# A change to a kernel

A Trainium2 kernel in raw Bass. Each change is traced through the code before it is run; then its result is given, and at the end why.

## The inputs

From the reference program:

~~~python
D_MODEL = 1024
BATCH = 1
SEQ = 512
DEPTH = 2
GRID_W = 64
CTX_LEN = 256
HEAD_DIM = 64
A_HEADS = 8
A_KV_HEADS = 2
B_HEADS = 8
Q_BLOCK = 128
NA_ROWS_MAX = 8
NA_COLS = 16
ROPE_THETA = 10000.0
GLA_HEADS = 4
GLA_DK = D_MODEL // 2
GLA_DV = D_MODEL
GLA_GATE_RANK = 16
GLA_GATE_NORM = 16.0
GLA_CHUNK = 64
N_EXPERTS = 16
EC_CAPACITY = 2
EXPERT_FF = 1024
N_EVEN = (DEPTH + 1) // 2
N_ODD = DEPTH // 2
ATTN_SIZES = (A_HEADS * HEAD_DIM, A_KV_HEADS * HEAD_DIM, A_KV_HEADS * HEAD_DIM, B_HEADS * HEAD_DIM, B_HEADS * HEAD_DIM, B_HEADS * HEAD_DIM)
ATTN_HEADS = (A_HEADS, A_KV_HEADS, A_KV_HEADS, B_HEADS, B_HEADS, B_HEADS)
ATTN_IN = A_HEADS * HEAD_DIM + 2 * A_KV_HEADS * HEAD_DIM + 3 * B_HEADS * HEAD_DIM
ATTN_MIX = (A_HEADS + B_HEADS) * HEAD_DIM
GLA_SIZES = (GLA_DK, GLA_DK, GLA_DV, GLA_DV, GLA_GATE_RANK, GLA_GATE_RANK)
GLA_IN = 2 * GLA_DK + 2 * GLA_DV + 2 * GLA_GATE_RANK
EPS = 1e-6
kernel_name = 'hybrid_gqa_natten_gla_ecmoe_prefix'
~~~

The reference program's inputs, by name, type and shape:

~~~text
x: float32 [1, 512, 1024]
c: float32 [1, 1024]
ctx: float32 [1, 256, 1024]
c_ctx: float32 [1024]
ada_w: float32 [2, 1024, 6144]
ada_b: float32 [2, 6144]
norm1_g: float32 [2, 1024]
norm2_g: float32 [2, 1024]
attn_w_in: float32 [1, 1024, 2304]
attn_w_out: float32 [1, 1024, 1024]
a_q_norm: float32 [1, 64]
a_k_norm: float32 [1, 64]
b_q_norm: float32 [1, 64]
b_k_norm: float32 [1, 64]
na_rpb: float32 [1, 8, 15, 31]
gla_w_in: float32 [1, 1024, 3104]
gla_gk_w_f: float32 [1, 16, 512]
gla_gk_b_f: float32 [1, 512]
gla_gk_w_b: float32 [1, 16, 512]
gla_gk_b_b: float32 [1, 512]
gla_o_norm: float32 [1, 256]
gla_w_out: float32 [1, 1024, 1024]
moe_router: float32 [2, 1024, 16]
moe_w_gate: float32 [2, 16, 1024, 1024]
moe_w_up: float32 [2, 16, 1024, 1024]
moe_w_down: float32 [2, 16, 1024, 1024]
~~~

## The kernel

This version passes the check below. Parts that the changes do not touch are left out, as marked.

~~~python
from collections import namedtuple
from contextlib import ExitStack
import numpy as np
import concourse.bass as bass
from concourse import mybir
F32R = mybir.dt.float32r
WBUF = 3
F32 = mybir.dt.float32
U32 = mybir.dt.uint32
I32 = mybir.dt.int32
ALU = mybir.AluOpType
ACT = mybir.ActivationFunctionType
# ... lines 13 to 15 left out
P = 128
D = 1024
KD = D // P
LAT, CTX = 512, 256
TOK = LAT + CTX
LT, CT = LAT // P, CTX // P
TT = LT + CT
# ... lines 23 to 33 left out
BW = 512
SLOTS = 6
SLOT = 4096
NSH = DR - 1
C_ID, C_ROPE, C_MASKF, C_MASKB, C_RESET = 0, 128, 128 + LT * 128, 256 + LT * 128, 384 + LT * 128
# ... lines 39 to 61 left out
def build(nc, A, out, stop=None):
    ctx = ExitStack()
    with ctx:
        def sb(name, shape, dt=F32):
            return ctx.enter_context(nc.sbuf_tensor(name, shape, dt))
        def sem(name):
            return ctx.enter_context(nc.semaphore(name))
        H = sb("H", [P, TT, D])
        RING = sb("RING", [P, SLOTS, SLOT])
        CONST = sb("CONST", [P, C_ALL])
        VCOL = sb("VCOL", [P, 2, 88])
        SC = sb("SC", [P, KD, 2])
        SCT = sb("SCT", [P, 2, KD, 2])
        MCOL = sb("MCOL", [P, 2, 48, 2])
# ... lines 76 to 83 left out
        STAT = sb("STAT", [P, 320])
        PS = ctx.enter_context(nc.psum_tensor("PS", [P, 8 * BW], F32))
        def bank(b, n=1):
            return PS[:, b * BW:(b + n) * BW]
        ident = CONST[:, C_ID:C_ID + P]
# ... lines 89 to 92 left out
        passed = sem("passed")
# ... lines 94 to 101 left out
        place, filled = {}, [0] * SLOTS
# ... lines 103 to 105 left out
        slot_full = [sem(f"slot_full{s}") for s in range(SLOTS)]
        slot_free = [sem(f"slot_free{s}") for s in range(SLOTS)]
        consts_loaded, small_loaded = sem("consts_loaded"), sem("small_loaded")
        engine_done = {k: sem(f"phase_done_{k}") for k in ("pe", "dve", "act", "pool")}
        def slot(name, k=KD):
            return RING[:, place[name][0], :].rearrange("p (k n) -> p k n", k=k)
        def wait_full(eng, name):
            s, n = place[name]
            eng.wait_ge(slot_full[s], 16 * (n + 1))
# ... lines 115 to 135 left out
        def free(name):
            return slot_free[place[name][0]]
# ... lines 138 to 141 left out
        def end(eng, me):
            eng.drain().then_inc(engine_done[me], 1)
        h_loaded = sem("h_loaded")
        bias_copied = sem("bias_copied")
        bias_loaded = sem("bias_loaded")
        bias_masked = sem("bias_masked")
        vec_loaded = sem("vec_loaded")
# ... lines 149 to 155 stand in the diff
            ins.then_inc(dve_step, 1)
            nc.vector.wait_ge(dve_step, steps["dve"])
        def act_after(ins):
            steps["act"] += 1
            ins.then_inc(act_step, 1)
            nc.scalar.wait_ge(act_step, steps["act"])
        def pool_after(ins):
            steps["pool"] += 1
            ins.then_inc(pool_step, 1)
            nc.gpsimd.wait_ge(pool_step, steps["pool"])
        def group(tag, *names):
            return named(**{n: sem(f"{n}_{tag}") for n in names})
        def uses(sems, counts):
            sems = sems._asdict()
            out, before = [], {k: 0 for k in sems}
            for c in counts:
# ... lines 172 to 178 stand in the diff
                  stored1=8 * t * w) for t, w in ((TT, 0), (TT, 1), (TT, 0), (LT, 1))])))
        prj = group("prj", "product", "squares", "inverse", "rstd", "v_out", "scaled", "stage",
                    "turned", "evac")
        att = group("att", "scores", "biased", "negmax", "probs", "normal", "turned", "evac_act",
                    "evac_dve", "mixed", "evac_mix")
        outp = uses(group("out", "gate_turned", "gate_act", "product", "added"),
                    [dict(gate_turned=1, gate_act=1, product=t, added=t) for t in (TT, LT)])
        routing = ("logits", "shifted", "exps", "aff", "turned", "packed", "routed", "gate_turned", "gate_act")
        rt = uses(group("route", *routing), [dict.fromkeys(routing, 1)] * 2)
        once = ("silu", "hidden", "h_turned", "routes", "idx_next", "ht_high", "ht_low", "y_act", "y_dve")
        ahead = ("x_turned", "xt_act", "xt_dve", "xt_high", "xt_low")
        moe = uses(group("moe", "zeroed", "gathered", "scattered", "readback0", "readback1", "added", *once, *ahead,
# ... lines 191 to 193 left out
        gp = group("gp", "product", "evac_act", "z_out", "gate_x", "gate_abs", "gate_exp", "gate_ln", "cum", "raw")
        gs = group("gs", "e_pos", "e_neg", "diff", "e_diff", "qdec", "kinv", "kst", "kturned", "kst_out",
                   "s0", "s0_out", "a_done", "a_out", "upd", "state", "o_done", "o_out")
        mg = group("mg", "squares", "inverse", "rstd", "scaled", "turned", "evac")
        block = ctx.enter_context(nc.Block())
        wout_a2 = sem("wout_a2")
        wz_loaded = sem("wz_loaded")
        acc_cleared = [sem(f"moe_sum_cleared{l}") for l in range(2)]
# ... lines 202 to 205 left out
        with ExitStack() as shared:
            UT = shared.enter_context(nc.sbuf_tensor("UT", [P, KD, TOK], F32))
            XR = shared.enter_context(nc.sbuf_tensor("XR", [P, 9984], F32))
        WSPLIT = sb("WSPLIT", [P, WBUF, 2, D], F32R)
        sb("XR_below", [P, 9984 - 4 * KD * NPAD])
        XSPLIT = sb("XSPLIT", [P, 2, KD, NPAD], F32R)
        HSPLIT = sb("HSPLIT", [P, 2, KD, NPAD], F32R)
        def xr(at, *shape):
            n = int(np.prod(shape))
            assert at + n <= 9984
            v = XR[:, at:at + n]
# ... lines 217 to 228 stand in the diff
        def qk(j, n=1):
            return QK_A[:, j:j + n] if j < 5 else QK_B[:, j - 5:j - 5 + n]
        BIAS = RING[:, 0:2, :].rearrange("p s n -> p (s n)")[:, 0:B_H * NSH * GRID_W]
        BIAS_N = B_H * NSH * GRID_W // BW
        PROB = xr(3840, 3, TOK)
        PROBT = xr(3840 + 3 * TOK, 2, TOK)
        SQ = xr(3840, 2, BW)
        STAGE = xr(3840 + 1024, 2, BW)
        ROT = xr(3840 + 2048, BW)
        STAGE2 = xr(3840 + 2560, 2, BW)
# ... lines 239 to 244 left out
        GV = ring012[:, 0:TT * D].rearrange("p (t n) -> p t n", t=TT)
        OG = ring012[:, TT * D:(TT + LT) * D].rearrange("p (t n) -> p t n", t=LT)
        GQ = ring012[:, (TT + LT) * D:].rearrange("p (j n) -> p j n", j=G_H)
        GK = xr(0, G_H, TOK)
        CUM = [xr(3072, G_H, TOK), xr(6144, G_H, TOK)]
        GLN, ZT = MROW[:, 0, 0:TOK], MROW[0:48, 1, 0:TOK]
        GO = UT[:, :, :].rearrange("p k t -> p (k t)")[:, 0:LT * D].rearrange("p (t n) -> p t n", t=LT)
        OT = RING[:, 4, :].rearrange("p (k t) -> p k t", k=KD)
        gates = [(d, j) for d in range(2) for j in range(G_H)]
        def lane(d):
            r = RING[:, 3 + d, :]
            return named(QZ=r[:, 0:1024], TMP=r[:, 1024:1792], KI=r[:, 1792:2304], KS=r[:, 2304:3072],
                         AT=r[:, 3072:3584], S=r[:, 3584:4096].rearrange("p (b e) -> p b e", b=2),
                         DEC=STAT[:, 80 + 8 * d:88 + 8 * d],
# ... lines 259 to 265 left out
        def by_slice(row):
            return row.rearrange("p (x k) -> p k x", k=KD)
        MSR = STAT[:, 0:16]
        PH = STAT[:, 16:64]
        SM = STAT[:, 64:80]
        xhat = xr(0, TT, D)
# ... lines 272 to 278 stand in the diff
                    sp.wait_ge(slot_free[s], n)
                sp.dma_start(slot(name) if dst is None else dst, src).then_inc(slot_full[s], 16)
            def load_ada(l, c):
                load(("ada", l, c), A["ada_w"][l].rearrange("(p k) n -> p k n", p=P)[:, :, c * BW:(c + 1) * BW])
            def after_phase(n):
                for done in engine_done.values():
                    sp.wait_ge(done, n)
            def load_experts(l, ready):
                w3 = [A[w][l].rearrange("e (p k) n -> p e k n", p=P)
                      for w in ("moe_w_gate", "moe_w_up", "moe_w_down")]
                def half_matrix(s, e):
                    return w3[s // 2][:, bass.ds(e, 1) if not isinstance(e, int) else slice(e, e + 1),
                                      4 * (s % 2):4 * (s % 2) + 4, :].rearrange("p e k n -> p (e k) n")
                for s, wait in ready:
                    wait()
                    sp.wait_ge(slot_free[s], place[("moe", l, 0, s)][1])
                    sp.dma_start(RING[:, s, :].rearrange("p (k n) -> p k n", k=4), half_matrix(s, 0)).then_inc(slot_full[s], 16)
                def refill(slots, e):
                    for s in slots:
                        sp.wait_ge(slot_free[s], e + place[("moe", l, 0, s)][1])
                        sp.dma_start(RING[:, s, :].rearrange("p (k n) -> p k n", k=4), half_matrix(s, e)
                                     ).then_inc(slot_full[s], 16)
                refill(range(4), 1)
                with sp.Fori(2, E) as e:
                    refill(range(4), e)
                    refill(range(4, 6), e - 1)
                refill(range(4, 6), E - 1)
            def load_win(c):
                lo, hi = c * BW, min((c + 1) * BW, ATTN_IN)
                load(("win", c), A["attn_w_in"][0].rearrange("(p k) n -> p k n", p=P)[:, :, lo:hi],
# ... lines 309 to 314 stand in the diff
            for c in (0, 1):
                load_win(c)
            for i, c in enumerate(range(4, 12)):
                load_ada(0, c)
                if i in (1, 3, 5):
                    load_win(2 + i // 2)
            load_ada(1, 0)
            after_phase(3)
            sp.wait_ge(bias_copied, 48)
            for half in range(2):
                for h in range(B_H):
                    src = bass.AP(RPB.tensor, 96 + h * DR * DC + (1 - half) * DC + NA_COLS - GRID_W,
# ... lines 327 to 333 stand in the diff
            for a, arrived in enumerate((slot_full[place[("wout", 0, 0)][0]], wout_a2)):
# ... lines 335 to 341 stand in the diff
            load_experts(0, [(s, {0: lambda: sp.wait_ge(att.biased, B_H * LT),
                                  3: lambda: after_phase(4)}.get(s, lambda: None)) for s in (0, 1, 3, 4, 2, 5)])
            w = A["gla_w_in"][0].rearrange("(p k) n -> p k n", p=P)
            for c in range(6):
                load(("gla", c), w[:, :, c * BW:(c + 1) * BW])
            after_phase(11)
            for h in range(2):
                load(("wout", 1, h), A["gla_w_out"][0][h * 512:(h + 1) * 512, :].rearrange("(k p) n -> p k n", p=P),
                     slot(("wout", 1, h), 4))
            load_experts(1, [(s, {0: lambda: after_phase(12),
                                  4: lambda: after_phase(13)}.get(s, lambda: None)) for s in (0, 1, 2, 5, 3, 4)])
            after_phase(15)
            sp.dma_start(out.rearrange("(t p) d -> p t d", p=P), H[:, 0:LT, :]).then_inc(out_stored, 16)
            sp.wait_ge(out_stored, 16)
        @block.tensor
# ... lines 357 to 379 stand in the diff
                def logits(t):
                    pe.wait_ge(s.evac_act, s.n.evac_act + t + 1)
                    pe.wait_ge(s.evac_dve, s.n.evac_dve + t + 1)
                    for k in range(KD):
                        last = mm(bank(4)[:, t * E:(t + 1) * E], UT[:, k, t * P:(t + 1) * P], RW[:, l, k, :],
                                  start=(k == 0), stop=(k == KD - 1))
                    if t == tiles - 1:
                        last.then_inc(rt[l].logits, 1)
                for t in range(tiles):
# ... lines 389 to 392 left out
                    for k in range(KD):
                        last = nc.tensor.transpose(bank(2 * (t % 2) + k // 4)[:, (k % 4) * P:(k % 4 + 1) * P],
                                                   xhat[:, t, k::KD], ident)
                    last.then_inc(s.turned, 1)
# ... lines 397 to 400 left out
            def gate_rows(s, l, vec, b0):
                for w in range(2):
                    for k in range(KD):
                        last = mm(bank(b0 + 2 * w + k // 4)[:, (k % 4) * P:(k % 4 + 1) * P],
                                  MCOL[:, l, vec * KD + k, w:w + 1].to_broadcast([P, P]), ident, start=True, stop=True)
                last.then_inc(s.gate_turned, 1)
            def out_projection(l, tiles, MIXT):
# ... lines 408 to 413 left out
                for t in range(tiles):
# ... lines 415 to 421 left out
                    last.then_inc(s.product, 1)
                pe.drain().then_inc(free(("wout", l, 0)), 1)
                pe.drain().then_inc(free(("wout", l, 1)), 1)
            def route(l, tiles):
# ... lines 426 to 430 left out
                last.then_inc(s.turned, 1)
# ... lines 432 to 438 left out
            def experts(l):
# ... lines 440 to 446 left out
                def product(e, i, sl, k, first, out, X):
                    if k == 3:
                        pe.wait_ge(slot_free[sl], place[("moe", l, 0, sl)][1] + 1 + (e if sl < 4 else e - 1))
                    else:
                        pe.wait_ge(s.low, s.n.low + parts_done(e, i))
                    w, kk = WSPLIT[:, buffer_of(e, i)], (sl % 2) * 4 + k
# ... lines 453 to 457 left out
                def step(e):
                    first, final = isinstance(e, int) and e == 0, isinstance(e, int) and e == E
                    for i, sl, k, _ in slices(e):
# ... lines 461 to 473 left out
                        product(e, i, sl, k, first, (0, 2, 4)[sl // 2], XSPLIT if sl < 4 else HSPLIT)
# ... lines 475 to 481 left out
                turn_rows(XG, s.x_turned)
                pe.wait_ge(s.padded, s.n.padded + 1)
                step(0)
                step(1)
                with pe.Fori(2, E) as e:
                    step(e)
# ... lines 488 to 495 stand in the diff
            norm_turn(0, 0, TT)
            end(pe, "pe")
            begin(pe, "pe", 2)
            units = [(c, t) for c in range(5) for t in range(TT)]
            def turn_heads(u):
                c, t = units[u]
# ... lines 502 to 507 left out
                for cols in ((0, 1, 2, 3), (0, 2, 3), (0, 1, 2, 3), (0, 1))[c]:
                    last = nc.tensor.transpose(bank(4 + u % 2)[:, cols * P:(cols + 1) * P],
                                               src[:, cols * P:(cols + 1) * P], ident)
                last.then_inc(prj.turned, 1)
            for u, (c, t) in enumerate(units):
                w = min(BW, ATTN_IN - c * BW)
# ... lines 514 to 518 left out
                for k in range(KD):
                    last = mm(bank(u % 4)[:, 0:w], UT[:, k, t * P:(t + 1) * P], slot(("win", c))[:, k, 0:w],
                              start=(k == 0), stop=(k == KD - 1))
                last.then_inc(prj.product, 1)
                if t == TT - 1:
                    pe.drain().then_inc(free(("win", c)), 1)
# ... lines 525 to 529 left out
            def attend(first, N):
                for i in range(first, N + 3):
                    if i < N:
# ... lines 533 to 540 left out
                        mm(bank(b0 + 1)[:, 0:CTX], q, key[:, LAT:TOK], start=True, stop=True).then_inc(att.scores, 1)
                        ada((3, i))
                    j = i - 2
                    if first <= j < N:
# ... lines 545 to 552 left out
                        last.then_inc(att.turned, 1)
# ... lines 554 to 600 left out
            for c in range(2):
                wait_full(pe, ("gla", c))
                for j in range(G_H):
                    for lo, hi in ((0, LAT), (LAT, TOK))[:1 + c]:
# ... lines 605 to 608 left out
                        last.then_inc(gp.product, 1)
                pe.drain().then_inc(free(("gla", c)), 1)
            for lo, hi in ((0, LAT), (LAT, TOK)):
# ... lines 612 to 614 left out
                last.then_inc(gp.product, 1)
            for c in range(2, 6):
                wait_full(pe, ("gla", c))
                for t in range(TT if c < 4 else LT):
# ... lines 619 to 622 left out
                    last.then_inc(gp.product, 1)
                pe.drain().then_inc(free(("gla", c)), 1)
# ... lines 625 to 636 left out
            for h in range(G_H):
# ... lines 638 to 667 left out
                for i in range(2 * LT):
                    for d in range(2):
# ... lines 670 to 684 left out
                        if i < 2 * LT - 1:
                            half = slice(eo * CHUNK, (eo + 1) * CHUNK)
                            mm(bank(b0 + 2)[:, 256:512], L.KS[half, t * P:(t + 1) * P],
# ... lines 688 to 690 left out
            for t in range(LT):
# ... lines 692 to 694 left out
                for k in range(KD):
                    last = nc.tensor.transpose(bank(2 * (t % 2) + k // 4)[:, (k % 4) * P:(k % 4 + 1) * P],
                                               GO[:, t, k * P:(k + 1) * P], ident)
                last.then_inc(mg.turned, 1)
# ... lines 699 to 703 left out
            norm_turn(1, 1, LT)
            route(1, LT)
            end(pe, "pe")
            begin(pe, "pe", 14)
            experts(1)
            end(pe, "pe")
        @block.vector
# ... lines 711 to 721 stand in the diff
                            dve.wait_ge(ada_s.cols, 6 * l + i + 1)
                            at = 48 + KD * (i // 3)
                            v.scalar_tensor_tensor(out=ACOL[:, l, i // 3], in0=MCOL[:, l, i * KD:(i + 1) * KD, :], scalar=1.0,
                                                   in1=VCOL[:, l, at:at + KD].unsqueeze(2).to_broadcast([P, KD, 2]),
                                                   op0=ALU.add, op1=ALU.mult)
            def norm(l, w, tiles):
                s = norm_s[(l, w)]
                dve.wait_ge(s.sumsq, s.n.sumsq + tiles)
                dve_after(v.tensor_scalar(MSR[:, 0:tiles], STAT[:, 304:304 + tiles], 1.0 / D, EPS, ALU.mult, ALU.add))
                v.reciprocal(STAT[:, 8:8 + tiles], MSR[:, 0:tiles]).then_inc(s.inverse, 1)
                dve.wait_ge(s.rstd, s.n.rstd + 1)
                for t in range(tiles + 1):
                    if t < tiles:
                        v.tensor_scalar(xhat[:, t, :], H[:, t, :], MSR[:, t:t + 1], None, ALU.mult).then_inc(s.xhat, 1)
                    if t:
                        u = t - 1
                        dve.wait_ge(s.turned, s.n.turned + u + 1)
                        st = 0 if u < LT else 1
                        for k in range(4, KD):
                            last = v.tensor_scalar(UT[:, k, u * P:(u + 1) * P],
                                                   bank(2 * (u % 2) + 1)[:, (k - 4) * P:(k - 3) * P],
                                                   ACOL[:, l, w, k, st:st + 1], MCOL[:, l, 3 * w * KD + k, st:st + 1],
                                                   ALU.mult, ALU.add)
                        last.then_inc(s.evac_dve, 1)
            def residual(l, tiles):
# ... lines 747 to 751 left out
                for t in range(tiles):
                    dve.wait_ge(s.product, s.n.product + t + 1)
# ... lines 754 to 756 left out
                    v.engine_nop().then_inc(s.added, 1)
            def route(l, tiles):
# ... lines 759 to 776 left out
                v.engine_nop().then_inc(s.aff, 1)
                dve.wait_ge(s.turned, s.n.turned + 1)
# ... lines 779 to 792 left out
                v.engine_nop().then_inc(s.packed, 1)
# ... lines 794 to 798 left out
            def experts(l):
# ... lines 800 to 803 left out
                v.engine_nop().then_inc(s.zeroed, 1)
# ... lines 805 to 809 left out
                v.engine_nop().then_inc(s.padded, 1)
# ... lines 811 to 825 left out
                def weigh(e):
                    dve.wait_ge(s.routes, s.n.routes + e + 1)
                    dve.wait_ge(s.used, s.n.used + first_slice(e + 2))
                    v.tensor_scalar(Y[0:n, BW:D], bank(5)[0:n], GCUR[0:n, :], None, ALU.mult).then_inc(s.y_dve, 1)
                def step(e):
# ... lines 831 to 835 left out
                    for i, sl, k, _ in slices(e):
# ... lines 837 to 849 left out
                        if i == (GU - 1 if first else GU + 2):
                            dve.wait_ge(s.silu, s.n.silu + e + 1)
                            dve.wait_ge(s.used, s.n.used + first_slice(e) + GU)
                            v.tensor_tensor(HID[0:n], SIL[0:n], bank(2, 2)[0:n], ALU.mult).then_inc(s.hidden, 1)
# ... lines 854 to 859 left out
                weigh(E - 1)
                buf = xr(0, 2, D)
                dve.wait_ge(rt[l].gate_act, rt[l].n.gate_act + 1)
                for t in range(TT if l == 0 else LT):
                    dve.wait_ge((s.readback0, s.readback1)[t % 2], s.n.readback0 + 16 * (t // 2 + 1))
                    b = buf[:, t % 2, :]
# ... lines 866 to 880 stand in the diff
            norm(0, 0, TT)
            end(dve, "dve")
            begin(dve, "dve", 2)
            for u, (c, t) in enumerate([(c, t) for c in range(5) for t in range(TT)]):
                if c == 4:
                    dve.wait_ge(prj.product, u + 1)
                    v.engine_nop().then_inc(prj.scaled, 1)
                    ada((2, u))
# ... lines 889 to 892 left out
                dve_after(v.tensor_reduce(ph[:, 0:8], SQ[:, u % 2, :].rearrange("p (h d) -> p h d", d=HD), X_AXIS, ALU.add))
                dve_after(v.tensor_scalar(ph[:, 8:16], ph[:, 0:8], 1.0 / HD, EPS, ALU.mult, ALU.add))
                v.reciprocal(ph[:, 16:24], ph[:, 8:16]).then_inc(prj.inverse, 1)
                dve.wait_ge(prj.rstd, u + 1)
                if u >= 2:
                    dve.wait_ge(prj.turned, u - 1)
                st = STAGE[:, u % 2, :]
                last = v.tensor_tensor(st.rearrange("p (h d) -> p h d", d=HD), ps.rearrange("p (h d) -> p h d", d=HD),
                                       ph[:, 0:8].unsqueeze(2).to_broadcast([P, 8, HD]), ALU.mult)
# ... lines 902 to 935 left out
                v.engine_nop().then_inc(prj.stage, 1)
# ... lines 937 to 939 left out
            def softmax(first, N):
                nbias = 0
                for i in range(first, N + 3):
                    if i < N:
# ... lines 944 to 947 left out
                        if u.biased:
                            nbias += 1
                            lo = (u.head * NSH + (ROWS - 2 - 2 * u.t)) * GRID_W
                            v.tensor_tensor(bank(b0), bank(b0), BIAS[:, lo:lo + LAT], ALU.add).then_inc(att.biased, 1)
# ... lines 952 to 958 left out
                    if first <= j < N:
# ... lines 960 to 963 left out
                        v.tensor_scalar(pr, pr, SM[:, 9:10], None, ALU.mult).then_inc(att.normal, 1)
# ... lines 965 to 968 left out
                    if first <= j < N:
                        dve.wait_ge(att.turned, j + 1)
# ... lines 971 to 974 left out
            for i in range(0, BIAS_N, 2):
                dve.wait_ge(bias_flipped, i + 1)
                v.tensor_copy(BIAS[:, i * BW:(i + 1) * BW], bank(i % 4)).then_inc(bias_evac_dve, 1)
# ... lines 978 to 998 left out
            for i, (d, j) in enumerate(gates):
                dve.wait_ge(gp.gate_abs, i + 1)
                bcol = VCOL[:, 1, 80 + 4 * d + j:81 + 4 * d + j]
                v.tensor_scalar(GTMP, bank(4 + 2 * (i % 2), 2)[:, 0:TOK], bcol, 0.0, ALU.add, ALU.min).then_inc(gp.gate_x, 1)
# ... lines 1003 to 1012 left out
                v.engine_nop().then_inc(gp.cum, 1)
# ... lines 1014 to 1018 left out
            for h in range(G_H):
                for d in range(2):
# ... lines 1021 to 1035 left out
                    v.engine_nop().then_inc(gs.qdec, 1)
# ... lines 1037 to 1043 left out
                    v.tensor_tensor(L.KI, L.KI, GK[:, h, 0:LAT], ALU.mult).then_inc(gs.kinv, 1)
                    dve.wait_ge(gs.e_diff, n + 1)
                    v.tensor_tensor(L.KS, L.TMP, GK[:, h, :], ALU.mult).then_inc(gs.kst, 1)
                for d in range(2):
# ... lines 1048 to 1056 left out
                    v.engine_nop().then_inc(gs.a_out, 1)
                for i in range(2 * LT):
                    for d in range(2):
                        L = lanes[d]
                        if i < 2 * LT - 1:
# ... lines 1062 to 1067 left out
                            v.scalar_tensor_tensor(out=L.S[:, (i + 1) % 2, :], in0=L.S[:, i % 2, :],
                                                   scalar=L.DEC[:, c:c + 1], in1=bank(4 * d + 2)[:, 256:512],
                                                   op0=ALU.mult, op1=ALU.add).then_inc(gs.state, 1)
                        if i % 2:
# ... lines 1072 to 1079 left out
                            else:
                                dve.wait_ge(gs.o_out, k - 1)
                                v.tensor_tensor(o, o, ob, ALU.add).then_inc(gs.o_out, 1)
            end(dve, "dve")
            begin(dve, "dve", 11)
            st = STAT[:, 0:48]
            dve.wait_ge(mg.squares, LT * G_H)
            dve_after(v.tensor_scalar(st[:, 16:32], st[:, 0:16], 1.0 / G_DV, EPS, ALU.mult, ALU.add))
            v.reciprocal(st[:, 32:48], st[:, 16:32]).then_inc(mg.inverse, 1)
            dve.wait_ge(mg.rstd, 1)
            for t in range(LT):
                o = GO[:, t, :].rearrange("p (h e) -> p h e", h=G_H)
                dve_after(v.tensor_tensor(o, o, st[:, 4 * t:4 * t + 4].unsqueeze(2).to_broadcast([P, G_H, G_DV]), ALU.mult))
                dve_after(v.tensor_tensor(o, o, ONORM[:, :].unsqueeze(1).to_broadcast([P, G_H, G_DV]), ALU.mult))
                v.tensor_tensor(GO[:, t, :], GO[:, t, :], OG[:, t, :], ALU.mult).then_inc(mg.scaled, 1)
# ... lines 1095 to 1098 left out
            begin(dve, "dve", 13)
            norm(1, 1, LT)
            route(1, LT)
            end(dve, "dve")
            begin(dve, "dve", 14)
            experts(1)
            end(dve, "dve")
# ... lines 1106 to 1118 stand in the diff
                    act_after(a(sq_junk, H[:, t, :], ACT.Square, accum_out=STAT[:, 304 + t:305 + t]))
                    act.drain().then_inc(norm_s[(l, w)].sumsq, 1)
            def norm(l, w, tiles):
                s = norm_s[(l, w)]
                act.wait_ge(s.inverse, s.n.inverse + 1)
                a(MSR[:, 0:tiles], STAT[:, 8:8 + tiles], ACT.Sqrt).then_inc(s.rstd, 1)
                for u in range(tiles):
                    act.wait_ge(s.turned, s.n.turned + u + 1)
                    st = 0 if u < LT else 1
                    for k in range(4):
                        last = a(UT[:, k, u * P:(u + 1) * P], bank(2 * (u % 2))[:, k * P:(k + 1) * P], ACT.Identity,
                                 bias=MCOL[:, l, 3 * w * KD + k, st:st + 1], scale=ACOL[:, l, w, k, st:st + 1])
                    last.then_inc(s.evac_act, 1)
            def experts(l):
                s, n = moe[l], NSLOT[l]
                XT, SIL, Y = xr(1024, KD, NPAD), xr(3584, D), xr(4608, D)
                def modulate(e):
                    act.wait_ge(s.x_turned, s.n.x_turned + e + 1)
                    for k in range(4):
                        b = bank(6)[:, k * P:k * P + n]
                        for st, lo, hi in ((0, 0, CAP_L), (1, CAP_L, n))[:1 if n == CAP_L else 2]:
                            last = a(XT[:, k, lo:hi], b[:, lo:hi], ACT.Identity, bias=MCOL[:, l, 3 * KD + k, st:st + 1],
                                     scale=ACOL[:, l, 1, k, st:st + 1])
                    last.then_inc(s.xt_act, 1)
                def higher_rows(e):
                    act.wait_ge(s.xt_act, s.n.xt_act + e + 1)
                    act.wait_ge(s.xt_dve, s.n.xt_dve + e + 1)
                    a(XSPLIT[:, 0], XT, ACT.Copy).then_inc(s.xt_high, 1)
# ... lines 1147 to 1150 left out
                def weigh(e):
                    act.wait_ge(s.routes, s.n.routes + e + 1)
                    act.wait_ge(s.used, s.n.used + first_slice(e + 2))
                    a(Y[0:n, 0:BW], bank(4)[0:n], ACT.Copy, scale=GCUR[0:n, :]).then_inc(s.y_act, 1)
                def step(e):
# ... lines 1156 to 1160 left out
                    for i, sl, k, owner in slices(e):
                        if k == 0:
                            act.wait_ge(slot_full[sl], (owner + place[("moe", l, 0, sl)][1] + 1) * 16)
                        if not first or i >= WBUF:
                            act.wait_ge(s.used, s.n.used + first_slice(e) + i + 1 - WBUF)
                        a(WSPLIT[:, buffer_of(e, i), 0], RING[:, sl, k * D:(k + 1) * D], ACT.Copy).then_inc(s.high, 1)
# ... lines 1167 to 1191 left out
            def vectors(eng, l, what):
                for at, src in what:
                    n = int(np.prod(src.shape)) // D
                    eng.dma_start(VCOL[:, l, at:at + KD * n].rearrange("p (v k) -> p v k", k=KD),
                                  src.rearrange("(v p k) -> p v k", p=P, k=KD)).then_inc(
                                      vec_loaded if at >= 64 else consts_loaded, 16)
            vectors(act, 0, ((64, A["c"][0]), (72, A["c_ctx"])))
            act.dma_start(CONST[:, :], A["shape_constants"]).then_inc(consts_loaded, 16)
# ... lines 1200 to 1212 stand in the diff
            end(act, "act")
            begin(act, "act", 2)
            act_units = [(c, t) for c in range(5) for t in range(TT)]
            def evac_heads(u):
                c, t = act_units[u]
                if c == 4:
                    return
                act.wait_ge(prj.turned, u + 1)
                b = bank(4 + u % 2)
                tok = slice(t * P, (t + 1) * P)
                for i, (col, num, dst, gain) in enumerate((
                        ((0, 4, 0, None),), ((0, 1, 4, None), (2, 2, 5, 0)), ((0, 2, 7, 0), (2, 2, 9, 1)), ((0, 2, 11, 1),))[c]):
                    src = b[:, col * P:(col + num) * P].rearrange("p (j x) -> p j x", x=P)
                    if gain is None:
                        last = a(qk(dst, num)[:, :, tok], src, ACT.Copy)
                    else:
                        last = a(qk(dst, num)[:, :, tok], src, ACT.Copy, scale=GB[:, gain:gain + 1])
                last.then_inc(prj.evac, 1)
            for u, (c, t) in enumerate(act_units):
                b = bank(u % 4)
                act.wait_ge(prj.product, u + 1)
                if c < 4:
                    if u >= 2:
                        act.wait_ge(prj.scaled, u - 1)
                    a(SQ[:, u % 2, :], b, ACT.Square).then_inc(prj.squares, 1)
                if c == 1:
                    a(V[:, t, 0:P], b[:, P:2 * P], ACT.Copy).then_inc(prj.v_out, 1)
                elif c == 3:
                    a(V[:, t, P:P + 256], b[:, 256:512], ACT.Copy).then_inc(prj.v_out, 1)
                elif c == 4:
                    a(V[:, t, P + 256:P + 512], b[:, 0:256], ACT.Copy).then_inc(prj.v_out, 1)
                else:
                    act.drain().then_inc(prj.v_out, 1)
                if c < 4:
                    act.wait_ge(prj.inverse, u + 1)
                    ph = PH[:, 24 * (u % 2):24 * (u % 2) + 24]
# ... lines 1249 to 1255 stand in the diff
                for i in range(first, N + 3):
                    if i < N:
                        u = heads[i]
                        lo = 0 if u.t < LT else LAT
                        act.wait_ge(att.negmax, i + 1)
                        if i >= 3:
# ... lines 1262 to 1268 stand in the diff
                        if j >= 2:
                            act.wait_ge(att.mixed, j - 1)
                        if heads[j].t < LT:
                            a(PROBT[:, j % 2, 0:LAT], bank(4), ACT.Copy).then_inc(att.evac_act, 1)
                        else:
                            act.drain().then_inc(att.evac_act, 1)
                    j = i - 3
                    if first <= j < N:
                        u = heads[j]
                        act.wait_ge(att.mixed, j + 1)
                        a(UT[u.base:u.base + HD, u.mix, u.t * P:(u.t + 1) * P], bank(6)[u.base:u.base + HD, 0:P],
                          ACT.Copy).then_inc(att.evac_mix, 1)
            exponentials(0, N_A)
            for i in range(1, BIAS_N, 2):
                act.wait_ge(bias_flipped, i + 1)
                a(BIAS[:, i * BW:(i + 1) * BW], bank(i % 4), ACT.Copy).then_inc(bias_evac_act, 1)
# ... lines 1285 to 1288 left out
            a(by_slice(MROW[:, 0, :]), bank(4, 2).rearrange("p (k x) -> p k x", k=KD), ACT.Copy).then_inc(outp[0].gate_act, 1)
            squares(0, 1, TT, outp[0])
            end(act, "act")
            def route(l, tiles):
# ... lines 1293 to 1299 left out
                act.drain().then_inc(s.gate_act, 1)
# ... lines 1301 to 1315 left out
            def out_bank():
                act.wait_ge(gp.product, n_out + 1)
                return bank(n_out % 4)
            for c in range(2):
                for j in range(G_H):
                    if c == 0:
                        a(GQ[:, j, :], out_bank(), ACT.Copy, scale=G_DK ** -0.5).then_inc(gp.evac_act, 1)
                        n_out += 1
                    else:
                        for lo, hi in ((0, LAT), (LAT, TOK)):
                            a(GK[:, j, lo:hi], out_bank()[:, 0:hi - lo], ACT.Copy).then_inc(gp.evac_act, 1)
                            n_out += 1
            for lo, hi in ((0, LAT), (LAT, TOK)):
                a(ZT[:, lo:hi], out_bank()[0:48, 0:hi - lo], ACT.Copy).then_inc(gp.evac_act, 1)
                n_out += 1
            for c in range(2, 4):
                for t in range(TT):
                    a(GV[:, t, (c - 2) * BW:(c - 1) * BW], out_bank(), ACT.Copy).then_inc(gp.evac_act, 1)
                    n_out += 1
            for c in range(4, 6):
                for t in range(LT):
                    a(OG[:, t, (c - 4) * BW:(c - 3) * BW], out_bank(), ACT.Silu).then_inc(gp.evac_act, 1)
# ... lines 1338 to 1350 left out
            for h in range(G_H):
# ... lines 1352 to 1362 left out
                for d in range(2):
                    L = lanes[d]
                    act.wait_ge(gs.kturned, 2 * h + d + 1)
                    a(L.KS, bank(4 * d, 2)[:, 0:TOK], ACT.Copy).then_inc(gs.kst_out, 1)
            end(act, "act")
            begin(act, "act", 11)
            for t in range(LT):
                for h in range(G_H):
                    a(xr(9216, G_DV), GO[:, t, h * G_DV:(h + 1) * G_DV], ACT.Square,
                      accum_out=STAT[:, 4 * t + h:4 * t + h + 1]).then_inc(mg.squares, 1)
                    act.wait_ge(mg.squares, 4 * t + h + 1)
            act.wait_ge(mg.inverse, 1)
            a(STAT[:, 0:16], STAT[:, 32:48], ACT.Sqrt).then_inc(mg.rstd, 1)
            for t in range(LT):
                act.wait_ge(mg.turned, t + 1)
# ... lines 1378 to 1384 left out
            a(by_slice(MROW[:, 0, :]), bank(4, 2).rearrange("p (k x) -> p k x", k=KD), ACT.Copy).then_inc(outp[1].gate_act, 1)
# ... lines 1386 to 1395 left out
        def _(pool):
            g = nc.gpsimd
            for i, g_ in enumerate(("a_q_norm", "a_k_norm")):
                pool.dma_start(GA[:, i, :], A[g_][0:1, :].to_broadcast([P, HD])).then_inc(small_loaded, 16)
            for i, g_ in enumerate(("b_q_norm", "b_k_norm")):
                for half in range(2):
                    pool.dma_start(GB[half * HD:(half + 1) * HD, i:i + 1],
                                   A[g_].rearrange("a d -> d a")).then_inc(small_loaded, 16)
            for l in range(2):
                pool.dma_start(RW[:, l], A["moe_router"][l].rearrange("(p k) e -> p k e", p=P)).then_inc(small_loaded, 16)
# ... lines 1406 to 1409 left out
            for at, src in ((80, A["gla_gk_b_f"]), (84, A["gla_gk_b_b"])):
                pool.dma_start(VCOL[:, 1, at:at + 4], src[0].rearrange("(j p) -> p j", p=P), allow_slow_non_contiguous=True).then_inc(small_loaded, 16)
            pool.dma_start(ONORM[:, :], A["gla_o_norm"][0:1, :].to_broadcast([P, G_DV])).then_inc(small_loaded, 16)
            pool.dma_start(GKW[0:16, :], A["gla_gk_w_f"][0]).then_inc(small_loaded, 16)
            pool.dma_start(GKW[32:48, :], A["gla_gk_w_b"][0]).then_inc(small_loaded, 16)
# ... lines 1415 to 1426 left out
            def experts(l):
# ... lines 1428 to 1438 left out
                def scatter(e):
# ... lines 1440 to 1446 left out
                    pool.indirect_dma_start(ACC[l], bass.IndirectOffsetOnAxis(IDXS[0:n, 0:1], 0), Y[0:n, :], None,
                                            compute_op=ALU.add).then_inc(s.scattered, 16)
# ... lines 1449 to 1491 left out
            pool.drain().then_inc(bias_masked, 1)
# ... lines 1493 to 1532 left out
~~~

## The check

Each version is built for the chip and then run in the instruction-level simulator with its race detector on. The run must end, and the outputs must be finite and agree with the reference within bounds. A version can fail by a data race, a semaphore race, a deadlock, NaN or inf, wrong values, a read of memory that it has not written, or a refusal by the build. The simulator fills memory that was never written with NaN and refuses most reads of bytes that still belong to an earlier tile.

## Change 1, to the kernel above

~~~diff
--- before.py
+++ after.py
@@ -149,7 +149,7 @@
         bias_flipped, bias_evac_dve, bias_evac_act = sem("bias_flipped"), sem("bias_evac_dve"), sem("bias_evac_act")
         out_stored = sem("out_stored")
         dve_step, act_step, pool_step = sem("dve_step"), sem("act_step"), sem("pool_step")
-        cond_ready, cond_exp = sem("cond_ready"), sem("cond_exp")
+        cond_exp = sem("cond_exp")
         steps = {"dve": 0, "act": 0, "pool": 0}
         def dve_after(ins):
             steps["dve"] += 1
@@ -172,7 +172,7 @@
                 out.append(named(**sems, n=named(**before)))
                 before = {k: before[k] + c[k] for k in before}
             return out
-        ada_s = group("ada", "product", "rows", "turned", "cols")
+        ada_s = group("ada", "summed", "turned", "cols")
         norm_s = dict(zip(((0, 0), (0, 1), (1, 0), (1, 1)), uses(
             group("norm", "sumsq", "inverse", "rstd", "xhat", "turned", "evac_act", "evac_dve", "stored0", "stored1"),
             [dict(sumsq=t, inverse=1, rstd=1, xhat=t, turned=t, evac_act=t, evac_dve=t, stored0=8 * t * w,
@@ -217,12 +217,29 @@
             return v if len(shape) == 1 else v.rearrange(
                 "p (a b) -> p a b" if len(shape) == 2 else "p (a b c) -> p a b c",
                 **dict(zip("abc", shape)))
-        def ada_steps(l, vectors):
-            return [x for v in vectors for x in (("chunk", l, 2 * v), ("chunk", l, 2 * v + 1), ("turn", l, v))]
-        ada_at = {(0, i): [x] for i, x in enumerate(ada_steps(0, (0, 1)))}
-        ada_at |= {(2, 2 * i + 1): [x] for i, x in enumerate(ada_steps(0, (2, 3, 4, 5)))}
-        ada_at |= {(3, 5 * i + 3): [x] for i, x in enumerate(ada_steps(1, range(6)))}
-        ADA_ROWS = XR[0:2, 7800:8824]
+        ada_at = {}
+        def ada_streams(l, vec):
+            return 2 if l == 0 or vec < 2 else 1
+        def ada_place(place, *steps):
+            ada_at.setdefault(place, []).extend(steps)
+        def ada_chunk(phase, at, l, c, counts, turn_after, cols_after):
+            k = 0
+            for i, n in enumerate(counts):
+                ada_place((phase, at + i), *(("slice", l, c, kk) for kk in range(k, k + n)))
+                k += n
+            if c % 2:
+                ada_place((phase, at + len(counts) - 1 + turn_after), ("turn", l, c // 2))
+                ada_place((phase, at + len(counts) - 1 + cols_after), ("cols", l, c // 2))
+        for c in range(4):
+            ada_chunk(0, c, 0, c, (KD,), 0, 1)
+        for c in range(4, 12):
+            ada_chunk(2, (c - 4) * 18 // 5, 0, c, (3, 3, 2), 0, 1)
+        for c in range(4):
+            ada_chunk(3, 12 * c, 1, c, (1,) * KD, 1, 2)
+        for c in range(4, 12):
+            ada_chunk(3, 48 + (c - 4) * 11 // 2, 1, c, (2, 2, 2, 2), 1, 2)
+        ADA_SUM = xr(7800, 2, D)
+        ONE = STAT[:, 312:313]
         V = xr(0, TT, (A_KV + B_H) * HD)
         QK_A = RING[:, 2, 0:5 * TOK].rearrange("p (j t) -> p j t", j=5)
         QK_B = RING[:, 3:5, :].rearrange("p s n -> p (s n)")[:, 0:8 * TOK].rearrange("p (j t) -> p j t", j=8)
@@ -272,7 +289,6 @@
         sq_junk = xr(6144, D)
         @block.sync
         def _(sp):
-            sp.dma_start(H[:, 0:LT, :], A["x"][0].rearrange("(t p) d -> p t d", p=P)).then_inc(h_loaded, 16)
             def load(name, src, dst=None):
                 s, n = place[name]
                 if n:
@@ -309,6 +325,7 @@
                      slot(("win", c))[:, :, 0:hi - lo])
             for c in range(2):
                 load_ada(0, c)
+            sp.dma_start(H[:, 0:LT, :], A["x"][0].rearrange("(t p) d -> p t d", p=P)).then_inc(h_loaded, 16)
             sp.dma_start(H[:, LT:TT, :], A["ctx"][0].rearrange("(t p) d -> p t d", p=P)).then_inc(h_loaded, 16)
             for c in range(2, 4):
                 load_ada(0, c)
@@ -327,7 +344,7 @@
                                   [[1, GRID_W], [DC, NSH], [1, GRID_W]])
                     sp.dma_start(BIAS[half * GRID_W:(half + 1) * GRID_W, h * NSH * GRID_W:(h + 1) * NSH * GRID_W]
                                  .rearrange("p (s c) -> p s c", s=NSH), src).then_inc(bias_loaded, 16)
-            for c in range(1, 9):
+            for c in range(1, 5):
                 load_ada(1, c)
             sp.wait_ge(att.scores, N_A)
             dst = RING[:, place[("wout", 0, 0)][0], :].rearrange("p (k n) -> p k n", k=4)
@@ -335,7 +352,7 @@
                 sp.dma_start(dst[a * HD:(a + 1) * HD],
                              A["attn_w_out"][0][a * 256:(a + 1) * 256, :].rearrange("(j p) n -> p j n", p=HD)
                              ).then_inc(arrived, 16)
-            for c in range(9, 12):
+            for c in range(5, 12):
                 load_ada(1, c)
             load(("wout", 0, 1), A["attn_w_out"][0][512:1024, :].rearrange("(k p) n -> p k n", p=P),
                  slot(("wout", 0, 1), 4))
@@ -357,23 +374,16 @@
         def _(pe):
             mm = nc.tensor.matmul
             def ada(where):
-                for what, l, i in ada_at.get(where, ()):
-                    if what == "chunk":
-                        g = 12 * l + i
-                        wait_full(pe, ("ada", l, i))
-                        if g:
-                            pe.wait_ge(ada_s.rows, g)
-                        if g % 2 == 0 and g:
-                            pe.wait_ge(ada_s.cols, g // 2)
-                        for k in range(KD):
-                            last = mm(bank(7)[0:2, :], SC[:, k, :], slot(("ada", l, i))[:, k, :],
-                                      start=(k == 0), stop=(k == KD - 1))
-                        last.then_inc(ada_s.product, 1)
-                        pe.drain().then_inc(free(("ada", l, i)), 1)
-                    else:
-                        pe.wait_ge(ada_s.rows, 12 * l + 2 * i + 2)
-                        for k in range(KD):
-                            last = nc.tensor.transpose(bank(7)[:, 2 * k:2 * k + 2], ADA_ROWS[:, k::KD], ident[0:2, 0:2])
+                for what, l, vec, *_ in ada_at.get(where, ()):
+                    if what == "turn":
+                        pe.wait_ge(ada_s.summed, 6 * l + vec + 1)
+                        if (l, vec) != (0, 0):
+                            pe.wait_ge(ada_s.cols, 6 * l + vec)
+                        ns = ada_streams(l, vec)
+                        for st in range(ns):
+                            for k in range(KD):
+                                last = mm(bank(7)[:, ns * k + st:ns * k + st + 1], ADA_SUM[:, st, k::KD], ONE,
+                                          start=True, stop=True)
                         last.then_inc(ada_s.turned, 1)
             def norm_turn(l, w, tiles):
                 s = norm_s[(l, w)]
@@ -488,8 +498,7 @@
                 step(E)
             pe.wait_ge(consts_loaded, ACT_CONSTS)
             pe.wait_ge(small_loaded, POOL_CONSTS)
-            pe.wait_ge(cond_ready, 1)
-            for i in range(6):
+            for i in range(5):
                 ada((0, i))
             end(pe, "pe")
             begin(pe, "pe", 1)
@@ -711,11 +720,31 @@
         def _(dve):
             v = nc.vector
             def ada(where):
-                for what, l, i in ada_at.get(where, ()):
-                    if what == "turn":
+                for what, l, i, *k in ada_at.get(where, ()):
+                    if what == "slice":
+                        k, cols = k[0], slice((i % 2) * BW, (i % 2 + 1) * BW)
+                        if k == 0:
+                            wait_full(dve, ("ada", l, i))
+                            if i % 2 == 0 and (l, i) != (0, 0):
+                                dve.wait_ge(ada_s.turned, 6 * l + i // 2)
+                        w = slot(("ada", l, i))[:, k, :]
+                        for st in range(ada_streams(l, i // 2)):
+                            total = ADA_SUM[:, st, cols]
+                            if k == 0:
+                                last = v.tensor_scalar(total, w, SC[:, k, st:st + 1], None, ALU.mult)
+                            else:
+                                last = v.scalar_tensor_tensor(out=total, in0=w, scalar=SC[:, k, st:st + 1], in1=total,
+                                                              op0=ALU.mult, op1=ALU.add)
+                            dve_after(last)
+                        if k == KD - 1:
+                            v.engine_nop().then_inc(free(("ada", l, i)), 1)
+                            if i % 2:
+                                v.engine_nop().then_inc(ada_s.summed, 1)
+                    if what == "cols":
                         dve.wait_ge(ada_s.turned, 6 * l + i + 1)
-                        v.tensor_tensor(MCOL[:, l, i * KD:(i + 1) * KD, :],
-                                        bank(7)[:, 0:16].rearrange("p (k w) -> p k w", w=2),
+                        columns = bank(7)[:, 0:16].rearrange("p (k w) -> p k w", w=2) if ada_streams(l, i) == 2 \
+                            else bank(7)[:, 0:KD].unsqueeze(2).to_broadcast([P, KD, 2])
+                        v.tensor_tensor(MCOL[:, l, i * KD:(i + 1) * KD, :], columns,
                                         VCOL[:, l, i * KD:(i + 1) * KD].unsqueeze(2).to_broadcast([P, KD, 2]),
                                         ALU.add).then_inc(ada_s.cols, 1)
                         if i in (1, 4):
@@ -866,15 +895,16 @@
                     dve_after(v.tensor_tensor(b, b, MROW[:, 0 if t < LT else 1, :], ALU.mult))
                     v.tensor_tensor(H[:, t, :], H[:, t, :], b, ALU.add).then_inc(s.added, 1)
             dve.wait_ge(cond_exp, 1)
+            dve_after(v.memset(ONE, 1.0))
             cv = VCOL[:, 0, 64:80].rearrange("p (w k) -> p k w", w=2)
             dve_after(v.tensor_scalar(SCT[:, 1], SCT[:, 0], 1.0, None, ALU.add))
             dve_after(v.reciprocal(SCT[:, 0], SCT[:, 1]))
-            v.tensor_tensor(SC[:, :, :], SCT[:, 0], cv, ALU.mult).then_inc(cond_ready, 1)
+            dve_after(v.tensor_tensor(SC[:, :, :], SCT[:, 0], cv, ALU.mult))
             dve.wait_ge(consts_loaded, ACT_CONSTS)
             dve.wait_ge(small_loaded, POOL_CONSTS)
             v.tensor_scalar(GA[:, 0, :], GA[:, 0, :], HD ** -0.5, None, ALU.mult)
             v.tensor_scalar(GB[:, 0:1], GB[:, 0:1], HD ** -0.5, None, ALU.mult)
-            for i in range(6):
+            for i in range(5):
                 ada((0, i))
             end(dve, "dve")
             begin(dve, "dve", 1)
@@ -1106,13 +1136,6 @@
         @block.scalar
         def _(act):
             a = nc.scalar.activation
-            def ada(where):
-                for what, l, i in ada_at.get(where, ()):
-                    if what == "chunk":
-                        act.wait_ge(ada_s.product, 12 * l + i + 1)
-                        if i % 2 == 0 and (l, i) != (0, 0):
-                            act.wait_ge(ada_s.turned, 6 * l + i // 2)
-                        a(ADA_ROWS[:, (i % 2) * BW:(i % 2 + 1) * BW], bank(7)[0:2, :], ACT.Copy).then_inc(ada_s.rows, 1)
             def squares(l, w, tiles, updated):
                 for t in range(tiles):
                     act.wait_ge(updated.added, updated.n.added + t + 1)
@@ -1200,13 +1223,10 @@
             vectors(act, 0, ((48, A["norm1_g"][0]), (0, A["ada_b"][0]), (56, A["norm2_g"][0])))
             act.wait_ge(vec_loaded, 32)
             a(SCT[:, 0], VCOL[:, 0, 64:80].rearrange("p (w k) -> p k w", w=2), ACT.Exp, scale=-1.0).then_inc(cond_exp, 1)
-            for i in range(6):
-                ada((0, i))
-                if i == 3:
-                    act.wait_ge(h_loaded, 32)
-                    for t in range(TT):
-                        act_after(a(sq_junk, H[:, t, :], ACT.Square, accum_out=STAT[:, 304 + t:305 + t]))
-                        act.drain().then_inc(norm_s[(0, 0)].sumsq, 1)
+            act.wait_ge(h_loaded, 32)
+            for t in range(TT):
+                act_after(a(sq_junk, H[:, t, :], ACT.Square, accum_out=STAT[:, 304 + t:305 + t]))
+                act.drain().then_inc(norm_s[(0, 0)].sumsq, 1)
             end(act, "act")
             begin(act, "act", 1)
             norm(0, 0, TT)
@@ -1249,7 +1269,6 @@
                     a(ph[:, 0:8], ph[:, 16:24], ACT.Sqrt).then_inc(prj.rstd, 1)
                 if u:
                     evac_heads(u - 1)
-                ada((2, u))
             end(act, "act")
             begin(act, "act", 3)
             def exponentials(first, N):
@@ -1262,7 +1281,6 @@
                             act.wait_ge(att.turned, i - 2)
                         a(PROB[:, i % 3, lo:TOK], bank(2 * (i % 2), 2)[:, lo:TOK], ACT.Exp, bias=SM[:, 3 + i % 3:4 + i % 3],
                           accum_out=SM[:, 6 + i % 3:7 + i % 3]).then_inc(att.probs, 1)
-                        ada((3, i))
                     j = i - 2
                     if first <= j < N:
                         act.wait_ge(att.turned, j + 1)
~~~

### Trace

1. The hunks, in order.
   - `cond_ready` is dropped. `ada_s` becomes `summed, turned, cols`.
   - The schedule `ada_at` is rebuilt. `ADA_ROWS` gives way to `ADA_SUM = xr(7800, 2, D)`, and `ONE = STAT[:, 312:313]` is added.
   - SP: the latent H load moves behind ada chunks 0 and 1. Layer 1 chunks 1 to 4 precede the `att.scores` wait, and 5 to 11 follow it.
   - PE: the weight products go. A "turn" sums partitions with `ONE` into bank 7.
   - DVE: "slice" accumulates into `ADA_SUM` and frees the slot; "cols" evacuates bank 7. `ONE` is set to 1, and `SC` is completed under `dve_after`.
   - ACT: all its ada work is removed.

2. Arithmetic. A slice forms ADA_SUM[p, st, n] = sum over k of w[p, k, n]·SC[p, k, st]. The turn multiplies `ADA_SUM[:, st, k::KD]` ([128, 128], step 8) by `ONE` ([128, 1]). This gives, in output partition m, the sum over p of column 8m+k. `VCOL` is filled by "(v p k) -> p v k", so row element 8m+k belongs at [m, k]. With ns=2, column 2k+st agrees with the "(k w)" view; with ns=1, columns 0:8 are broadcast over both streams. An even chunk fills columns 0:512 and an odd chunk 512:1024, as `(i % 2) * BW` says. The values match.

3. Is one stream enough for layer 1, vectors 2 to 5? The context half of MCOL then holds latent values. After the layer 1 attention the code runs `norm(1, 1, LT)` and `route(1, LT)`, and residual runs over LT tiles. In ACT `experts`, the second stream is dropped when `n == CAP_L`. `norm` for (1,0) uses vectors 0 and 1, which keep two streams. Context values of vectors 2 to 5 are written but affect no latent output in the printed lines.

4. Operand legality. `ADA_SUM` ends at 7800+2048=9848, below 9984. `scalar_tensor_tensor` has two SBUF tensors and an SBUF scalar, all starting at partition 0, so the quadrant hazard is absent. "cols" has one PSUM input, and the Trainium skill allows VectorE at most one. The matmul writes fp32 to one bank, with start on every product. By the skill, `first_mm` clears bits and not data, so sixteen single-column groups in bank 7 keep each other's results.

5. Who writes the new names first? `dve_after(v.memset(ONE, 1.0))` precedes any `summed`, for which PE waits. `SC` is completed under `dve_after` before the first slice on the same queue. At k=0 `tensor_scalar` overwrites the total, so no stale sum is read; later k read and write the same total, each followed by a completion wait. STAT 304:310 receives the ACT sums and leaves 312 alone; STAT has 320 columns.

6. Phase 0 by hand. Place 0: chunk 0, eight slices. Place 1: chunk 1, then `summed`=1; PE waits 1 and raises turned to 1. Place 2: cols 0 was appended first, then chunk 2, which waits turned≥1. Place 3: chunk 3, `summed`=2; PE waits summed≥2 and cols≥1. Place 4: cols 1. `range(5)` reaches it. MCOL and ACOL for vectors 0 and 1 exist before phase 1.

7. Reuse of ADA_SUM and bank 7. Every even chunk waits turned ≥ 6l+i//2: layer 1 chunk 0 waits 6, chunk 10 waits 11. Each turn waits cols ≥ 6l+vec, so the previous bank 7 read has finished. Cols waits turned 6l+vec+1. Both directions are covered.

8. Phase 2 places. Chunks 4 to 11 start at 0, 3, 7, 10, 14, 18, 21, 25. Turns fall at 5, 12, 20, 27 and cols at 6, 13, 21, 28, within the 30 units. Place 21 holds cols 4 ahead of chunk 10. DVE's c==4 branch prints `ada((2, u))` for u≥24. The PE call and the DVE call for u<24 lie in lines left out. Could a turn at unit u lock with DVE's slices of unit u? DVE waits only for `prj.turned` u−1, an earlier unit's turn, in the printed lines. Whether PE's call follows its product cannot be read from the page.

9. Does freeing the weights later starve the projection? Slots 2, 3 and 4 are being filled with QK, and the place table is left out. Chunks 4 to 10 are freed at units 2, 5, 9, 12, 16, 20, 23. Even with all ada chunks in one slot, win 2 comes after chunk 5 (needs unit 2; wanted at 12), win 3 after chunk 7 (unit 9; wanted at 18), and win 4 after chunk 9 (unit 16; wanted at 24). No cycle on that reading.

10. Phase 3. Layer 1 chunks 0 to 3 occupy 0–7, 12–19, 24–31, 36–43; chunk 4 starts at 48, 5 at 53, 11 at 86–89, with the last turn at 90 and cols at 91. A heads number 8·6=48 units and B heads likewise, 96 in all. SP loads chunk 4 after chunk 3 is freed at 43, then waits `att.scores` N_A, which with 48 A units is met before chunk 5 is wanted at 53. Had chunks 5 to 8 stayed ahead of that wait they would only have delayed wout. PE's turn at 20 needs DVE place 19, whose score is already issued. Cols at 21 needs PE's place 20. No cycle. PE's call is inside `if i < N`; DVE's is in a line left out.

11. Slot handover. DVE's `engine_nop` increments `slot_free` after `dve_after` has waited on every slice, so the refill cannot overtake a read. Each later load made through `load` waits on its slot's free count, so PE and DVE increments on the slots that it refills remain ordered.

12. XR neighbours. xhat ends at 6144, sq_junk at 7168, STAGE2 at 7424, PROBT at 3840+2304+1536=7680. All lie below 7800. The split tiles over XR serve the experts, after phase 3. Printed tenants of 8824–9848, such as `xr(9216, G_DV)`, are in phase 11. Lines 239–244 and most of the Pool code are not printed.

13. Removed waits. ACT's squares still wait `h_loaded` 32, both H loads, whatever their order. ACT leaves the ada chain entirely, so it loses no source. PE no longer reads SC, which retires `cond_ready`.

14. Weighing. No fault follows from the printed lines. The riskiest new access is the DVE overwrite of `ADA_SUM` while PE still reads it, closed by `dve.wait_ge(ada_s.turned, 6 * l + i // 2)`. The residual doubt is the position of the unseen `ada` calls and unseen users of XR above 8824. The forecast is a pass.

Verdict before the run: it passes the check (chance of passing: 80 in 100).

### Result

The version passed the check.

## Why change 1 passed

A near version failed with a data race:

~~~text
RaceCondition: Single-core race (core 0)
READ(SC) without proper synchronization with prior op WRITE(SC) which is DVE instruction #4, but this READ is only synchronized with DVE instructions through #3.
Prior Instruction I-5401 : DVE TensorTensor wait:S[dve_step]>=3 out=[dt.float32@SC_set:[[16, 128], [1, 16]]] in=[dt.float32@SCT_set:[[32, 128], [1, 16]], dt.float32@VCOL_set+64:[[176, 128], [1, 8], [8, 2]]] op=AluOpType.mult  update:S[cond_ready]++1
[cut]
~~~

From that version to this one:

~~~diff
--- before.py
+++ after.py
@@ -150,5 +150,5 @@
         out_stored = sem("out_stored")
         dve_step, act_step, pool_step = sem("dve_step"), sem("act_step"), sem("pool_step")
-        cond_ready, cond_exp = sem("cond_ready"), sem("cond_exp")
+        cond_exp = sem("cond_exp")
         steps = {"dve": 0, "act": 0, "pool": 0}
         def dve_after(ins):
@@ -499,5 +499,4 @@
             pe.wait_ge(consts_loaded, ACT_CONSTS)
             pe.wait_ge(small_loaded, POOL_CONSTS)
-            pe.wait_ge(cond_ready, 1)
             for i in range(5):
                 ada((0, i))
@@ -901,5 +900,5 @@
             dve_after(v.tensor_scalar(SCT[:, 1], SCT[:, 0], 1.0, None, ALU.add))
             dve_after(v.reciprocal(SCT[:, 0], SCT[:, 1]))
-            v.tensor_tensor(SC[:, :, :], SCT[:, 0], cv, ALU.mult).then_inc(cond_ready, 1)
+            dve_after(v.tensor_tensor(SC[:, :, :], SCT[:, 0], cv, ALU.mult))
             dve.wait_ge(consts_loaded, ACT_CONSTS)
             dve.wait_ge(small_loaded, POOL_CONSTS)
~~~

The easiest place to break was `SC`. In the old kernel PE read it as a matmul operand behind `pe.wait_ge(cond_ready, 1)`. After the change DVE itself reads it, as the `[P, 1]` scalar `SC[:, k, st:st + 1]` in each slice.

The line that keeps this right is `dve_after(v.tensor_tensor(SC[:, :, :], SCT[:, 0], cv, ALU.mult))`. It increments `dve_step` and makes DVE wait for that count before the first slice.

The near version kept `.then_inc(cond_ready, 1)` on that multiply, and PE, which no longer reads `SC`, was the engine that waited. The message agrees. The write is "DVE instruction #4" with `wait:S[dve_step]>=3` (memset, add and reciprocal are the three before it), and the read is ordered only "through #3". The message as cut does not name the reader; likely it is the first `tensor_scalar` slice. The waits on `consts_loaded` and `small_loaded` are for DMAs and do not order that write.

The rule comes from the Trainium skill, VectorE page, and the message applies it: the drain between two Vector instructions does not make a same-engine read-after-write safe. That page reports a `[P,1]` scalar operand read stale on trn2 when the very next Vector instruction reads it, and says that one intervening Vector instruction removes this. Here the `GA` and `GB` multiplies stand between the write and the first slice, so the race detector's report does not show that the chip would read stale data. This kernel on a chip: not run.

The trace in hindsight. Step 5 decided it: "`SC` is completed under `dve_after` before the first slice". Step 14 ranked the `ADA_SUM` overwrite as riskiest; the near run broke at `SC`.

False steps:
- Step 7, "Every even chunk waits": layer 0 chunk 0 does not, by `(l, i) != (0, 0)`; "each turn waits cols" likewise excepts `(l, vec) != (0, 0)`.
- Step 8, "DVE waits only for `prj.turned` u−1": the printed loop also waits `prj.product` and `prj.rstd` at u+1.
- Step 12, printed tenants above 8824 "are in phase 11": `CUM[1]`, `xr(6144, G_H, TOK)`, reaches 9216 with four heads, and its use, going by the printed `gp.cum` step, comes before phase 11.

Steps 8, 9, 10 and 12 rested on left-out lines: the `ada` calls, the slot table, the 48 and 96 units. The pass settles those doubts for the simulator.

To carry over: when a change moves the reader of a buffer onto the engine that writes it, check that this engine itself has a wait that covers the writer's completion, or an explicit drain, between the two; a semaphore that only another engine waits on, or program order on VectorE, does not by itself order the pair.
